# Forward pass of a mixer, FFN, MoE, SSD/GLA and attention network

A Trainium2 kernel in Tile, and a series of changes to it. Each change is traced through the code, then its result is given.

The kernel keeps the residual stream in `net.x` as two row tiles of 128 and passes it through the stages in `STAGES`. Weights are loaded in units into `raw` tiles and split into hi/lo pairs; `mm3` issues three TensorEngine matmuls per step into PSUM banks of tags `"a"` to `"d"`, two slots each. ScalarE and VectorE evacuate the banks, `residual` adds the result to `net.x`, and a norm object scales each row tile and, for most stages, turns it into the transposed pairs `xT`. Large working tiles share the tag `"w4"` and take a slot at their first write. Data dependencies, slot releases and the explicit `issue_after` and `add_manual_dep` edges order the work.

## The inputs

The reference program's inputs, by name, type and shape:

~~~text
x: float32 [1, 256, 1024]
norm_mix: float32 [2, 1024]
norm_ffn: float32 [2, 1024]
norm_final: float32 [1024]
w_in: float32 [2, 1024, 2560]
conv_w: float32 [2, 3, 512]
lru_conv_w: float32 [2, 4, 512]
lru_conv_b: float32 [2, 512]
lru_wa: float32 [2, 8, 64, 64]
lru_ba: float32 [2, 512]
lru_wx: float32 [2, 8, 64, 64]
lru_bx: float32 [2, 512]
lru_lambda: float32 [2, 512]
w_out: float32 [2, 1024, 1024]
ffn_w_gate: float32 [1, 1024, 3584]
ffn_w_up: float32 [1, 1024, 3584]
ffn_w_down: float32 [1, 3584, 1024]
w_router: float32 [1, 1024, 8]
moe_w_gate: float32 [1, 8, 1024, 3584]
moe_w_up: float32 [1, 8, 1024, 3584]
moe_w_down: float32 [1, 8, 3584, 1024]
even_norm_2: float32 [1, 1024]
even_w_in_2: float32 [1, 1024, 5408]
even_conv_w_2: float32 [1, 4, 1280]
even_conv_b_2: float32 [1, 1280]
even_a_log_2: float32 [1, 16]
even_dt_bias_2: float32 [1, 16]
even_d_skip_2: float32 [1, 16]
even_ssd_norm_2: float32 [1, 1024]
even_gate_w2_2: float32 [1, 16, 512]
even_gate_b_2: float32 [1, 512]
even_gla_norm_2: float32 [1, 128]
even_w_out_2: float32 [1, 2048, 1024]
odd_norm_2: float32 [1, 1024]
odd_w_in_2: float32 [1, 1024, 4096]
odd_w_out_2: float32 [1, 1024, 1024]
final_norm_2: float32 [1024]
~~~

## The kernel

This version passes the check below. Parts that the changes do not touch are left out, as marked.

~~~python
from contextlib import ExitStack
import numpy as np
import concourse.bass as bass
import concourse.tile as tile
from concourse import mybir
from concourse.masks import make_identity
F32 = mybir.dt.float32
F32R = mybir.dt.float32r
BF16 = mybir.dt.bfloat16
I32 = mybir.dt.int32
AF = mybir.ActivationFunctionType
ALU = mybir.AluOpType
AX = mybir.AxisListType
PSUM = bass.MemoryType.PSUM
P = 128
S = 256
D = 1024
FF = 3584
NE = 8
CAP = 128
NJ = FF // 512
EPS = 1e-6
def _units():
    u = []
    def cols(name, key, lead, n0, halves=(0, 1)):
        for kh in halves:
            u.append(((*name, kh), key, lead, "cols", (kh, n0)))
    def rows(name, key, lead, r0):
        u.append((name, key, lead, "rows", r0))
    def mixer(l):
        at = {"c": 0, "b": 512, "v": 1024, "u": 1536, "g": 2048}
        for b in "ugcvb":
            cols(("mix", l, b), "w_in", (l,), at[b])
        for n in (2, 3, 0, 1):
            rows(("mixo", l, n), "w_out", (l,), 256 * n)
# ... lines 36 to 65 left out
UNITS = _units()
UNIT_AT = {u[0]: n for n, u in enumerate(UNITS)}
# ... lines 68 to 80 left out
def _chan(v):
    v = v.reshape(-1, v.shape[-1] // P, P)
    return v.transpose(2, 0, 1).reshape(P, -1)
_PV = {}
# ... lines 85 to 94 left out
NPV = _pv_layout()
def _pad16(v):
    out = np.zeros((P, 1), np.float32)
    out[:16, 0] = v
    return out
def _pack_small(i):
# ... lines 101 to 121 left out
    gains = np.concatenate(
        [
            i["norm_ffn"][1], i["norm_final"], i["final_norm_2"], np.tile(i["even_gla_norm_2"][0], 8),
# ... lines 125 to 128 left out
def pack(i):
    i = {k: np.asarray(v) for k, v in i.items()}
    a = _pack_small(i)
    a["wpack"] = _pack_units(i)
    a["x"] = i["x"].reshape(2, P, D)
    a["wr"] = np.ascontiguousarray(i["w_router"][0].reshape(8, P, NE).transpose(1, 0, 2))
    a["gw2"] = i["even_gate_w2_2"][0]
    return a
class Pair:
    def __init__(self, hi, lo):
        self.hi, self.lo = hi, lo
    def __getitem__(self, at):
        return Pair(self.hi[at], self.lo[at])
class Halves:
    def __init__(self, k, pairs):
        self.k = k // len(pairs)
        self.pairs = [
            Pair(*(t.rearrange("p (k n) -> p k n", k=self.k) for t in (pair.hi, pair.lo))) for pair in pairs
        ]
    def __getitem__(self, at):
        k = at[1]
        return self.pairs[k // self.k][(at[0], k % self.k, *at[2:])]
class Net:
    def __init__(self, ctx, tc, a, out):
        self.tc, self.nc, self.a, self.out = tc, tc.nc, a, out
        nc = self.nc
        self.cp = ctx.enter_context(tc.tile_pool(name="cp", bufs=1))
        self.ps = ctx.enter_context(tc.tile_pool(name="ps", bufs=2, space=PSUM))
        self.n = 0
        self.since, self.behind, self.early = 4, [], []
        self.x = self.cp.tile([P, 2, D], F32, tag="x", name="x")
        self.ident = self.cp.tile([P, P], F32, tag="ident", name="ident")
        make_identity(nc, self.ident)
        self.ones = self.cp.tile([P, P], F32, tag="ones", name="ones")
        nc.gpsimd.memset(self.ones, 1.0)
        self.ones_b = self.cp.tile([P, P], BF16, tag="ones_b", name="ones_b")
        nc.gpsimd.memset(self.ones_b, 1.0)
        self.junk = self.cp.tile([P, 512], F32, tag="junk", name="junk")
        self.mhalf = self.cp.tile([P, 8], F32, tag="mhalf", name="mhalf")
        nc.gpsimd.memset(self.mhalf, -0.5)
    def load_x(self):
        nc = self.nc
        for t in range(2):
            nc.sync.dma_start(self.x[:, t], self.a["x"][t])
        self.pvt = self.cp.tile([P, NPV], F32, tag="pv", name="pv")
        nc.scalar.dma_start(self.pvt, self.a["pv"])
        self.wr = self.cp.tile([P, 8, NE], F32, tag="wr", name="wr")
        nc.scalar.dma_start(self.wr, self.a["wr"])
    def name(self, base):
        self.n += 1
        return f"{base}_{self.n}"
    def pv(self, name, k=0):
        at, n = _PV[name]
        assert k < n
        return self.pvt[:, at + k : at + k + 1]
    def unit(self, *key, order=None):
        nc, wp = self.nc, self.wp
        raw = wp.tile([P, 2048], F32, tag="raw", bufs=self.wbufs[0], name=self.name("raw"))
# ... lines 187 to 190 left out
        return self.split(raw, 2048, parts if order else None)
    def after_norm(self, early=False):
        order = ExitStack()
        for ins in self.early if early else self.behind:
            order.enter_context(self.tc.issue_after(ins.ins))
        return order
    def split(self, raw, n, parts=None):
        nc, wp = self.nc, self.wp
        pairs = [
            Pair(*(
                wp.tile([P, D], F32R, tag=tag, bufs=self.wbufs[i], name=self.name(tag))
# ... lines 202 to 214 left out
    def cols(self, *key):
        return [self.unit_view(key + (kh,), 4) for kh in range(2)]
    def unit_view(self, key, k, order=None):
        return Halves(k, self.unit(*key, order=order))
    def w4(self, shape=(4, 256), dtype=F32, base="t"):
        n = int(np.prod(shape))
        t = self.wk.tile([P, n], dtype, tag="w4", bufs=self.w4_bufs, name=self.name(base))
        if len(shape) == 1:
            return t
        names = "abc"[: len(shape)]
        return t.rearrange(
            f"p ({' '.join(names)}) -> p {' '.join(names)}", **{c: s for c, s in zip(names, shape)}
        )
    def bank(self, tag, shape):
        n = int(np.prod(shape))
        t = self.ps.tile([P, n], F32, tag=tag, bufs=2, name=self.name("ps" + tag))
        if len(shape) == 1:
            return t
        names = "abc"[: len(shape)]
        return t.rearrange(
            f"p ({' '.join(names)}) -> p {' '.join(names)}", **{c: s for c, s in zip(names, shape)}
        )
    def to_pair(self, src, pair):
        nc = self.nc
        return [
            nc.scalar.activation(pair.hi, src, AF.Copy),
            nc.vector.tensor_tensor(out=pair.lo, in0=src, in1=pair.hi.bitcast(F32), op=ALU.subtract),
        ]
    def scratch(self, dp):
# ... lines 244 to 246 left out
        self.xd, self.yd = (dp.tile([S + P, D], F32, tag=n, name=n) for n in ("xd", "yd"))
        for d in (self.xd, self.yd):
            nc.gpsimd.dma_start(d[S:], none)
        self.ad = dp.tile([16, S], F32, tag="ad", name="ad")
    def gain(self, row):
        g = self.w4((D,), F32, "gain")
        self.nc.gpsimd.dma_start(g, self.a["gains"][row : row + 1, :].broadcast_to([P, D]))
        return g
    def squares(self, x, halves=(0, 1), s=None):
        if s is None:
            s = self.cp.tile([P, 2], F32, tag="squares", bufs=4, name=self.name("squares"))
        for h in halves:
            self.square = self.nc.scalar.activation(
                self.junk, x[:, 512 * h : 512 * h + 512], AF.Square, accum_out=s[:, h : h + 1]
            )
        return s
    def rstd(self, s):
        nc = self.nc
        r = self.cp.tile([P, 3], F32, tag="rstd", bufs=4, name=self.name("rstd"))
        nc.vector.tensor_scalar(r[:, 0:1], s[:, 0:1], 1.0 / D, EPS, op0=ALU.mult, op1=ALU.add)
        nc.vector.scalar_tensor_tensor(r[:, 1:2], s[:, 1:2], 1.0 / D, r[:, 0:1], op0=ALU.mult, op1=ALU.add)
        return r
    def scaled(self, r):
        self.pow = self.nc.gpsimd.tensor_tensor(out=r[:, 2:3], in0=r[:, 1:2], in1=self.mhalf[:, :1], op=ALU.pow)
        return r[:, 2:3]
    def transposed(self, t, src, out, halves=(0, 1), tags="ab"):
        nc = self.nc
        for kh in halves:
            b = self.bank(tags[kh], (4, P))
            for k in range(4):
                self.turned = nc.tensor.transpose(
                    b[:, k], src[:, (4 * kh + k) * P : (4 * kh + k + 1) * P], self.ident
                )
            last = out(kh, b)
        return last
    def warm(self, n):
        b = self.bank("a", (4, P))
        for _ in range(n):
            self.nc.tensor.matmul(
                b, self.ones_b, self.ones_b.unsqueeze(1).to_broadcast([P, 4, P]), start=True, stop=True
            )
    def into(self, t, xT):
        return lambda kh, b: self.to_pair(b, xT[kh][:, :, t * P : (t + 1) * P])
    def new_xT(self):
        return [Pair(self.w4((4, S), F32R, "xTh"), self.w4((4, S), F32R, "xTl")) for _ in range(2)]
    def mm3(self, out, stat, mov, first, last):
        nc = self.nc
        nc.tensor.matmul(out, stat.hi, mov.hi, start=first, stop=False)
        nc.tensor.matmul(out, stat.hi, mov.lo, start=False, stop=False)
        nc.tensor.matmul(out, stat.lo, mov.hi, start=False, stop=last)
    def proj_cm(self, w, xT, m, out):
        for kh in range(2):
            for k in range(4):
                self.mm3(
                    out, w[kh][:, k, m * P : (m + 1) * P], xT[kh][:, k], kh == 0 and k == 0, kh == 1 and k == 3
                )
    def block_cm(self, key, xT, tags="ab", first=False):
        w = self.cols(*key)
        if first:
            banks = [self.bank("cd"[m % 2], (S,)) for m in range(4)]
            for kh in range(2):
                for m in range(4):
                    for k in range(4):
                        self.mm3(
                            banks[m], w[kh][:, k, m * P : (m + 1) * P], xT[kh][:, k],
                            kh == 0 and k == 0, kh == 1 and k == 3,
                        )
            return banks
        banks = []
        for mp in range(2):
            b = self.bank(tags[mp], (2, S))
            for i in range(2):
                self.proj_cm(w, xT, 2 * mp + i, b[:, i])
            banks.append(b)
        return banks
    def out_proj(self, keys, lhs, scale=None, nxt=None):
        if nxt is not None:
            nxt.load()
        banks = [[self.bank("cd"[t], (512,)) for _ in range(2)] for t in range(2)]
        last = len(keys) - 1
        def part(n, t, w):
            for h in range(2):
                for k in range(2):
                    self.mm3(
                        banks[t][h], lhs[n][:, k, t * P : (t + 1) * P], w[:, k, h * 512 : (h + 1) * 512],
                        n == 0 and k == 0, n == last and k == 1,
                    )
        tail = 3 if nxt is not None else 1
        for n, key in enumerate(keys[:-tail]):
            w = self.unit_view(key, 2)
            for t in range(2):
                part(n, t, w)
        ws = [self.unit_view(key, 2) for key in keys[-tail:]]
        for t in range(2):
            for i in range(tail):
                part(last - tail + 1 + i, t, ws[i])
            self.residual(t, banks[t], scale, nxt)
    def residual(self, t, banks, scale=None, nxt=None):
        nc = self.nc
        for h in range(2):
            xs = self.x[:, t, h * 512 : (h + 1) * 512]
            if scale is None:
                nc.vector.tensor_tensor(out=xs, in0=banks[h], in1=xs, op=ALU.add)
            else:
                nc.vector.scalar_tensor_tensor(xs, banks[h], scale(t), xs, op0=ALU.mult, op1=ALU.add)
        if nxt is not None:
            nxt.tile(t)
    def softplus(self, v, out, pool):
        nc = self.nc
        p, n = v.shape
        def tmp():
            return pool.tile([P, n], F32, tag=f"sp{n}", bufs=5, name=self.name("sp"))[:p]
# ... lines 359 to 370 left out
        nc.vector.scalar_tensor_tensor(out, v, 0.0, w, op0=ALU.max, op1=ALU.add)
    def turned_block(self, key, xT, out, norm):
        nc = self.nc
        w = self.cols(*key)
        for t in range(2):
            b = self.tm_bank(w, xT, t, "a", norm if t == 0 else None)
            s = self.w4((D,), F32, "tm")[:, :512]
            nc.scalar.activation(s, b, AF.Copy)
            self.turn4(s, "b", lambda p: nc.vector.tensor_copy(out[:, :, t * P : (t + 1) * P], p))
    def turn4(self, s, tag, done):
        p = self.bank(tag, (4, P))
        for k in range(4):
            self.nc.tensor.transpose(p[:, k], s[:, k * P : (k + 1) * P], self.ident)
        return done(p)
    def tm_bank(self, w, xT, t, tag="a", norm=None):
        b = self.bank(tag, (512,))
        for kh in range(2):
            for k in range(4):
                if norm is not None and kh == 1 and k == 2:
                    norm.second()
                self.mm3(b, xT[kh][:, k, t * P : (t + 1) * P], w[kh][:, k], kh == 0 and k == 0, kh == 1 and k == 3)
        return b
    def mixer_params(self):
        nc = self.nc
        lam = self.pvt[:, _PV["lam"][0] : _PV["lam"][0] + 8]
        self.sp2 = self.cp.tile([P, 8], F32, tag="sp2", name="sp2")
        neg = self.cp.tile([P, 8], F32, tag="neglam", name="neglam")
# ... lines 398 to 400 left out
        self.an = self.cp.tile([P, 1], F32, tag="an", name="an")
        nc.scalar.activation(self.an[:16], self.pv("alog")[:16], AF.Exp)
        self.sm4 = self.cp.tile([P, 8], F32, tag="sm4", name="sm4")
        nc.vector.tensor_scalar_mul(self.sm4, self.sp2, -2.0)
        self.hb = self.cp.tile([P, 16], F32, tag="hb", name="hb")
# ... lines 406 to 410 left out
        nc.vector.tensor_scalar_mul(self.hb, self.pvt[:, at : at + 16], 0.5)
    def mixer(self, l, norm, nxt):
        nc = self.nc
        bd = self.w4((D,), F32, "bd")
# ... lines 415 to 488 left out
        for mp in range(2):
            sl = slice(2 * mp, 2 * mp + 2)
            nc.vector.tensor_tensor(out=ya[:, sl], in0=pb[mp], in1=ya[:, sl], op=ALU.mult)
            self.to_pair(ya[:, sl], yap[:, sl])
        keys = [("mixo", l, n) for n in (2, 3, 0, 1)]
        self.out_proj(keys, [yb[:, 0:2], yb[:, 2:4], yap[:, 0:2], yap[:, 2:4]], nxt=nxt)
    def ffn(self, norm, nxt):
        nc = self.nc
        xT = norm.xT
        banks = [[self.bank("cd"[t], (512,)) for _ in range(2)] for t in range(2)]
        def part(j, n, t, hp, w):
            for h in range(2):
                for k in range(2):
                    self.mm3(
                        banks[t][h], hp[:, 2 * n + k, t * P : (t + 1) * P], w[:, k, h * 512 : (h + 1) * 512],
                        j == 0 and n == 0 and k == 0, j == NJ - 1 and n == 1 and k == 1,
                    )
        def down(j, hp):
            w = [self.unit_view(("fd", j, n), 2) for n in range(2)]
            for t in range(2):
                for n in range(2):
                    part(j, n, t, hp, w[n])
                if j == NJ - 1:
                    self.residual(t, banks[t], None, nxt)
        prev = None
        for j in range(NJ):
            if j == NJ - 2:
                nxt.load()
            wg = self.cols("fg", j)
            hp = Pair(self.w4((4, S), F32R, "hh"), self.w4((4, S), F32R, "hl"))
            if j == 0:
                wu = None
                for t in range(2):
                    bg = self.tm_bank(wg, xT, t, "a", norm if t == 0 else None)
                    wu = wu or self.cols("fu", j)
                    bu = self.tm_bank(wu, xT, t, "b")
                    h = self.w4((D,), F32, "h")[:, :512]
                    nc.scalar.activation(h, bg, AF.Silu)
                    nc.vector.tensor_tensor(out=h, in0=bu, in1=h, op=ALU.mult)
                    self.turn4(h, "ab"[t], lambda p: self.to_pair(p, hp[:, :, t * P : (t + 1) * P]))
                prev = hp
                continue
# ... lines 531 to 546 left out
    def route(self, logits, r, mp):
        nc, tc = self.nc, self.tc
        lg = mp.tile([P, 2, NE], F32, tag="lg", name="lg")
# ... lines 550 to 553 left out
        def small(shape, name, dt=F32):
            return mp.tile([P, *shape], dt, tag=name, name=name)
# ... lines 556 to 593 left out
    def overflow(self, norm, rest, flag):
        nc, tc = self.nc, self.tc
        with tc.If(flag > 0):
# ... lines 597 to 609 left out
            def load(at, shape, pick):
                n = int(np.prod(shape))
                r = self.wp.tile([P, 2048], F32, tag="raw", bufs=self.wbufs[0], name=self.name("raw"))[:, :n]
                r = r.rearrange("p (k n) -> p k n", k=shape[0])
                src = self.a["wpack"][bass.ds(at, 1)].rearrange("a p n -> p (a n)")
                nc.sync.dma_start(r, pick(src))
                return r
# ... lines 617 to 652 left out
    def slot_maps(self, comb, mp):
        nc = self.nc
        self.cols3 = mp.tile([P, 2, NE, 3], F32, tag="cols3", name="cols3")
# ... lines 656 to 662 left out
        self.empty = mp.tile([P, 2], F32, tag="empty", name="empty")
# ... lines 664 to 669 left out
    def slot_map(self, hot, e, mp):
# ... lines 671 to 674 left out
        at = mp.tile([P, 2], F32, tag="at", bufs=2, name=self.name("at"))
        row = mp.tile([P, 1], I32, tag="row", bufs=2, name=self.name("row"))
# ... lines 677 to 680 left out
    def rows_in(self, row):
        t = self.w4((D,), F32, "rows")
        self.nc.gpsimd.indirect_dma_start(
            out=t, out_offset=None, in_=self.xd, in_offset=bass.IndirectOffsetOnAxis(ap=row[:, :1], axis=0)
        )
        return t
    def one_hot_T(self, slot, e, mp):
# ... lines 688 to 696 left out
        return hT
    def gather(self, xn, hot, mp, rows=None):
        nc = self.nc
        xg = []
# ... lines 701 to 714 left out
    def moe(self, norm, nxt):
        nc, tc = self.nc, self.tc
        with ExitStack() as ctx:
            mp = ctx.enter_context(tc.tile_pool(name="mp", bufs=1))
# ... lines 719 to 741 left out
            def finish(e, po, hT):
# ... lines 743 to 746 left out
                for h in range(2):
                    self.to_pair(po[h], y[:, h])
                banks = [[self.bank("ab"[t], (512,)) for _ in range(2)] for t in range(2)]
                for t in range(2):
                    for h in range(2):
                        nc.tensor.matmul(banks[t][h], hT[:, t], y.hi[:, h], start=True, stop=False)
                        last = nc.tensor.matmul(banks[t][h], hT[:, t], y.lo[:, h], start=False, stop=True)
                        tc.add_manual_dep(
                            loaded, last.ins.name,
                            mybir.DependencyInfo(mybir.DependencyClass.NoSync, mybir.DependencyReason.DATA),
                            reason="issue order",
                        )
                self.overflow(norm, rest, flag)
                for t in range(2):
                    with tc.issue_after(nxt.scaled0.ins) if t and nxt is not None else ExitStack():
                        self.residual(t, banks[t], lambda t: comb[:, t, e : e + 1])
                    if nxt is not None:
                        nxt.tile(t)
            def down(e, j, hp, po):
                end = (0, 2, 1, 3) if e == NE - 1 and j == NJ - 1 else None
                w2 = [self.unit_view(("md", e, j, n), 2, end) for n in range(2)]
                steps = [(n, k, h) for n in range(2) for k in range(2) for h in range(2)]
                if e == NE - 1 and j == NJ - 1:
                    steps.sort(key=lambda s: s[2])
                for n, k, h in steps:
                    self.mm3(
                        po[h], hp[:, 2 * n + k], w2[n][:, k, h * 512 : (h + 1) * 512],
                        j == 0 and n == 0 and k == 0, j == NJ - 1 and n == 1 and k == 1,
                    )
            prev, rows_of = None, None
            for e in range(NE):
                for j in range(NJ):
                    self.piece = 512 if e == 0 and j < 2 else 2048
                    bg, bu = self.bank("a", (512,)), self.bank("b", (512,))
                    for kh in range(2):
# ... lines 782 to 828 left out
    def small_unit(self):
        raw = self.wp.tile([P, 2048], F32, tag="raw", bufs=self.wbufs[0], name=self.name("wsm"))[:, :D]
        self.nc.sync.dma_start(raw, self.a["sm"])
        return Halves(8, self.split(raw, D))
    def block_tm(self, key, xT, t_tags="ab"):
# ... lines 834 to 843 left out
        return banks
    def conv_silu(self, bank, m0, out):
        nc = self.nc
        for i in range(2):
            m = m0 + i
            pm = bank[:, i]
            w = [self.pv("sconv", 10 * tap + m) for tap in range(4)]
            nc.scalar.activation(out[:, i], pm, AF.Identity, bias=self.pv("sconvb", m), scale=w[3])
            for s in range(1, 4):
                nc.vector.scalar_tensor_tensor(
                    out[:, i, s:], pm[:, : S - s], w[3 - s], out[:, i, s:], op0=ALU.mult, op1=ALU.add
                )
        nc.scalar.activation(out, out, AF.Silu)
    def ssd_gla(self, norm, nxt):
        nc, tc = self.nc, self.tc
        with ExitStack() as ctx:
            sp = ctx.enter_context(tc.tile_pool(name="sp", bufs=1))
            xT = norm.xT
            def small(shape, name, dt=F32, p=P):
                return sp.tile([P, *shape], dt, tag=name, name=name)[:p]
            gw2 = small((512,), "gw2")
            nc.gpsimd.dma_start(gw2[32:48], self.a["gw2"])
            vt = [small((D,), f"v{t}") for t in range(2)]
            def values(n):
                w = self.cols("v1", n)
                for t in range(2):
                    b = self.tm_bank(w, xT, t, "ab"[t], norm if n == t == 0 else None)
                    nc.scalar.activation(vt[t][:, 512 * n : 512 * n + 512], b, AF.Copy)
            values(0)
            w = self.small_unit()
            pd = self.bank("c", (S,))
            for k in range(8):
                self.mm3(pd, w[:, k], xT[k // 4][:, k % 4], k == 0, k == 7)
            dtr, dt, dta = (small((S,), n, p=16) for n in ("dtr", "dt", "dta"))
            nc.vector.tensor_scalar_add(dtr, pd[:16], self.pv("dtb")[:16])
            glr = small((S,), "glr")
            nc.vector.tensor_copy(glr[32:48], pd[32:48])
            self.softplus(dtr, dt, sp)
            nc.vector.tensor_scalar(dta, dt, self.an[:16], -1.0, op0=ALU.mult, op1=ALU.mult)
            acs, rest = small((S,), "acs", p=16), small((P,), "rest", p=16)
            nc.vector.tensor_tensor_scan(acs, self.keep128[:16], dta, 0.0, op0=ALU.mult, op1=ALU.add)
            nc.vector.tensor_scalar(rest, acs[:, :P], -1.0, acs[:, P - 1 : P], op0=ALU.mult, op1=ALU.add)
            nc.gpsimd.dma_start(self.ad, acs)
            pt = self.bank("d", (5, 16))
            for n, v in enumerate((acs[:, :P], acs[:, P:], rest, dt[:, :P], dt[:, P:])):
                nc.tensor.transpose(pt[:, n], v, self.ident[:16, :16])
            tok = small((5, 16), "tok")
            nc.vector.tensor_copy(tok, pt)
            norm.rest()
            w = self.unit_view(("bc",), 8)
            pbc = self.bank("a", (2, S))
            for m in range(2):
                for k in range(8):
                    self.mm3(pbc[:, m], w[:, k, m * P : (m + 1) * P], xT[k // 4][:, k % 4], k == 0, k == 7)
            bc = small((2, S), "bc")
            self.conv_silu(pbc, 8, bc)
            cb = [small((384,), f"cb{g}") for g in range(2)]
            for g in range(2):
                pc = self.bank("d", (384,))
                rows = slice(64 * g, 64 * g + 64)
                nc.tensor.matmul(pc[:, :S], bc[rows, 0, :P], bc[rows, 1], start=True, stop=True)
                nc.tensor.matmul(pc[:, S:], bc[rows, 0, P:], bc[rows, 1, P:], start=True, stop=True)
                nc.vector.tensor_tensor(out=cb[g][:, :P], in0=pc[:, :P], in1=self.upper, op=ALU.mult)
                nc.scalar.activation(cb[g][:, P:S], pc[:, P:S], AF.Copy)
                nc.vector.tensor_tensor(out=cb[g][:, S:], in0=pc[:, S:], in1=self.upper, op=ALU.mult)
            xs = [self.w4(base="xs") for _ in range(2)]
            xdt = [self.w4((D,), F32, "xdt") for _ in range(2)]
            for n in range(2):
                pb = self.block_cm(("xs", n), xT)
                for mp in range(2):
                    self.conv_silu(pb[mp], 4 * n + 2 * mp, xs[n][:, 2 * mp : 2 * mp + 2])
                for t in range(2):
                    b = self.bank("d", (4, P))
                    for m in range(4):
                        nc.tensor.transpose(b[:, m], xs[n][:, m, t * P : (t + 1) * P], self.ident)
                    nc.vector.tensor_tensor(
                        out=xdt[t][:, 512 * n : 512 * n + 512].rearrange("p (h e) -> p h e", e=64),
                        in0=b.rearrange("p m (h e) -> p (m h) e", e=64),
                        in1=tok[:, 3 + t, 8 * n : 8 * n + 8].unsqueeze(2).to_broadcast([P, 8, 64]),
                        op=ALU.mult,
                    )
                if n:
                    values(n)
            gl = Gla(self, gw2, glr, sp)
            gl.scale(self.block_cm(("q1", 0), xT), self.block_cm(("k1", 0), xT))
            for m in range(8):
                py = self.bank("d", (S,))
                sums = sp.tile([P, 2, S], F32, tag="sums", bufs=2, name=self.name("sums"))
                nc.gpsimd.dma_start(
# ... lines 933 to 935 left out
                for i in range(2):
                    h = 2 * m + i
                    pa = sums[:, i]
                    mt = sp.tile([P, 3, P], F32, tag="mt", bufs=3, name=self.name("mt"))
                    for c, b in ((0, 0), (1, 2)):
                        nc.vector.tensor_scalar(
                            mt[:, b], pa[:, c * P : (c + 1) * P], tok[:, c, h : h + 1], 0.0,
                            op0=ALU.subtract, op1=ALU.min,
                        )
                    nc.scalar.activation(mt[:, 0::2], mt[:, 0::2], AF.Exp)
                    nc.scalar.activation(mt[:, 1], pa[:, P:], AF.Exp, bias=tok[:, 2, h : h + 1])
                    mf = mt.rearrange("p a b -> p (a b)")
                    nc.vector.tensor_tensor(out=mf, in0=mf, in1=cb[h // 8], op=ALU.mult)
# ... lines 949 to 957 left out
            for n in range(2):
                pb = self.block_cm(("z1", n), xT)
                y = Pair(self.w4((4, S), F32R, "yah"), self.w4((4, S), F32R, "yal"))
                for mp in range(2):
                    sl = slice(2 * mp, 2 * mp + 2)
                    sz = sp.tile([P, 2, S], F32, tag="sz", bufs=2, name=self.name("sz"))
# ... lines 964 to 966 left out
                    sq = ssq if n == 0 and mp == 0 else sp.tile([P, 512], F32, tag="sq", bufs=2, name=self.name("sq"))
# ... lines 968 to 993 left out
    def moba(self, norm, nxt):
        nc, tc = self.nc, self.tc
        with ExitStack() as ctx:
            sp = ctx.enter_context(tc.tile_pool(name="ap", bufs=1))
# ... lines 998 to 1004 left out
            q, kh, kl = (
                [[sp.tile([P, 4, S], F32R, tag=f"{c}{n}{par}", name=f"{c}{n}{par}") for par in range(2)] for n in range(2)]
# ... lines 1007 to 1034 left out
            for n in range(2):
# ... lines 1036 to 1038 left out
                for i in range(4):
# ... lines 1040 to 1045 left out
                    sz = sp.tile([P, S], F32, tag="sz", bufs=2, name=self.name("sz"))
# ... lines 1047 to 1052 left out
    def attend(self, h, q, kh, kl, v, out, sp):
# ... lines 1054 to 1060 left out
        st = sp.tile([P, 6], F32, tag="ast", bufs=4, name=self.name("ast"))
        p = sp.tile([P, 384], F32, tag="p", bufs=3, name=self.name("p"))
# ... lines 1063 to 1071 left out
        w = sp.tile([P, 384], F32, tag="pT", bufs=3, name=self.name("pT"))
# ... lines 1073 to 1076 left out
    def consts(self):
        nc, cp = self.nc, self.cp
        self.count = cp.tile([P, P], F32, tag="count", name="count")
        nc.gpsimd.iota(self.count, pattern=[[1, P]], base=1, channel_multiplier=0, allow_small_or_imprecise_dtypes=True)
        ones = self.ones
        self.lower = cp.tile([P, NE, NE], F32, tag="lower", name="lower")
# ... lines 1083 to 1086 left out
        self.before = cp.tile([P, P], BF16, tag="before", name="before")
# ... lines 1088 to 1091 left out
    def consts2(self, cp):
        nc, ones = self.nc, self.ones
        def select(out, src, pattern, op, base, mult):
            nc.gpsimd.affine_select(
                out=out, in_=src, pattern=pattern, compare_op=op, fill=0.0, base=base, channel_multiplier=mult
            )
        self.upper = cp.tile([P, P], F32, tag="upper", name="upper")
        select(self.upper, ones, [[1, P]], ALU.is_ge, 0, -1)
        self.upper64 = cp.tile([P, 64], F32, tag="upper64", name="upper64")
# ... lines 1101 to 1103 left out
        self.keep64 = cp.tile([P, S], F32, tag="keep64", name="keep64")
        self.keep128 = cp.tile([P, S], F32, tag="keep128", name="keep128")
# ... lines 1106 to 1108 left out
        self.ident_b = cp.tile([P, P], BF16, tag="ident_b", name="ident_b")
        nc.vector.tensor_copy(self.ident_b, self.ident)
        self.never = cp.tile([P, P], BF16, tag="never", name="never")
        nc.gpsimd.memset(self.never, -1e30)
        select(self.never, self.never, [[1, P]], ALU.is_gt, 0, -1)
class Norm:
    def __init__(self, net, row):
        self.net, self.row = net, row
        self.xr = [None] * 2
        self.xT = None
    def load(self):
        self.g = self.net.gain(self.row)
    def scale(self, t):
        net = self.net
        return net.scaled(net.rstd(net.squares(net.x[:, t])))
    def tile(self, t):
        r = self.scale(t)
        self.net.early = []
        self.scaled(t, r)
        if t == 0:
            self.turn(t)
        self.net.since = 4
    def second(self):
        self.turn(1)
        self.net.since = 4
    def scaled(self, t, r, x=None):
        net, nc = self.net, self.net.nc
        x = net.x[:, t] if x is None else x
        if self.xT is None:
            self.xT = net.new_xT()
        xr = self.xr[t] = net.w4((D,), F32, "xr")
        for h in range(2):
            sl = slice(512 * h, 512 * h + 512)
            g = self.g[h] if isinstance(self.g, list) else self.g[:, sl]
            last = nc.vector.scalar_tensor_tensor(xr[:, sl], x[:, sl], r, g, op0=ALU.mult, op1=ALU.mult)
        return last
    def turn(self, t):
        net = self.net
        last = net.transposed(t, self.xr[t], self.write(t))
        if t == 1:
            net.since, net.behind = 0, [*last, net.pow]
    def write(self, t):
        return self.net.into(t, self.xT)
    def all(self):
        for t in range(2):
            self.tile(t)
class Routed(Norm):
    def __init__(self, net, row):
        super().__init__(net, row)
        self.r = [None] * 2
    def tile(self, t):
        net, nc = self.net, self.net.nc
        if t == 0:
            self.xT = [net.w4((8, P), F32, "xT32") for _ in range(2)]
            self.logits = [None] * 2
            net.transposed(t, net.x[:, t], self.write(t))
            self.r[t] = self.scale(t)
            self.scaled(t, self.r[t])
            return
        def logits(n, kh):
            if kh == 0:
                self.logits[n] = net.bank("c", (NE,))
            for k in range(4 * kh, 4 * kh + 4):
                net.routed = nc.tensor.matmul(
                    self.logits[n], self.xT[n][:, k], net.wr[:, k], start=k == 0, stop=k == 7
                )
        with ExitStack() as order:
            after = lambda: order.enter_context(net.tc.issue_after(net.turned.ins))
            net.transposed(t, net.x[:, t], self.write(t), [0])
            after()
            logits(0, 0)
            last = net.transposed(t, net.x[:, t], self.write(t), [1])
            after()
            logits(0, 1)
            for kh in range(2):
                logits(1, kh)
        net.early = []
        xr = self.xr[t] = net.w4((D,), F32, "xr")
        halves = [slice(0, 512), slice(512, 1024)]
        for sl in halves:
            nc.vector.tensor_tensor(out=xr[:, sl], in0=net.x[:, t, sl], in1=self.g[:, sl], op=ALU.mult)
        self.r[t] = self.scale(t)
        with net.tc.issue_after(last.ins):
            for sl in halves:
                last = nc.scalar.activation(xr[:, sl], xr[:, sl], AF.Copy, scale=self.r[t])
        net.since, net.behind = 0, [last]
    def write(self, t):
        def copy(kh, b):
            nc = self.net.nc
            to = self.xT[t][:, 4 * kh : 4 * kh + 4]
            return nc.scalar.activation(to, b, AF.Copy) if kh else nc.vector.tensor_copy(to, b)
        return copy
class First(Norm):
    def __init__(self, net, row):
        super().__init__(net, row)
        g = net.w4((D,), F32, "grow")
        net.nc.sync.dma_start(g[:1], net.a["gains"][row : row + 1, :])
        self.g = [net.bank("cd"[h], (512,)) for h in range(2)]
        for h in range(2):
            net.nc.tensor.matmul(self.g[h], net.ones[:1], g[:1, 512 * h : 512 * h + 512], start=True, stop=True)
    def all(self):
        for t in range(2):
            self.scaled(t, self.scale(t))
        for t in range(2):
            self.turn(t)
class Norm2(Norm):
    def __init__(self, net, row0, row):
        super().__init__(net, row)
        self.row0 = row0
        self.r0 = [None] * 2
        self.x0 = [None] * 2
    def load(self):
        self.g0, self.g = self.net.gain(self.row0), self.net.gain(self.row)
        self.sink = self.net.w4((D,), F32, "sink")[:, :512]
    def tile(self, t):
        net, nc = self.net, self.net.nc
        s0, s1 = None, None
        x0 = self.x0[t] = net.w4((D,), F32, "x0")
        for h in range(2):
            sl = slice(512 * h, 512 * h + 512)
            s0 = net.squares(net.x[:, t], [h], s0)
            self.scaled0 = nc.vector.tensor_tensor(out=x0[:, sl], in0=net.x[:, t, sl], in1=self.g0[:, sl], op=ALU.mult)
        s1 = net.squares(x0, [0])
        self.scaled0 = nc.vector.tensor_tensor_reduce(
            self.sink, x0[:, 512:], x0[:, 512:], 1.0, 0.0, op0=ALU.mult, op1=ALU.add, accum_out=s1[:, 1:2]
        )
        m0 = self.r0[t] = net.rstd(s0)
        b = net.cp.tile([P, 3], F32, tag="both", bufs=2, name=net.name("both"))
        nc.vector.tensor_scalar_mul(m0[:, 0:1], m0[:, 1:2], EPS)
        nc.vector.scalar_tensor_tensor(b[:, 0:1], s1[:, 1:2], 1.0 / D, m0[:, 0:1], op0=ALU.mult, op1=ALU.add)
        small = nc.vector.scalar_tensor_tensor(b[:, 1:2], s1[:, 0:1], 1.0 / D, b[:, 0:1], op0=ALU.mult, op1=ALU.add)
        both = net.scaled(b)
        with net.tc.issue_after(small.ins):
            net.early = [net.square, self.scaled(t, both, x0)]
        if t == 0:
            net.warm(20)
            self.turn(t)
        else:
            net.behind = [*net.early, net.pow]
        net.since = 4
    def rest(self):
        for t in range(2):
            with self.net.after_norm():
                r0 = self.net.scaled(self.r0[t])
                self.net.nc.scalar.activation(self.net.x[:, t], self.x0[t], AF.Copy, scale=r0)
class Final:
    def __init__(self, net, row):
        self.net, self.row = net, row
    def load(self):
        self.g = self.net.gain(self.row)
    def tile(self, t):
        net, nc = self.net, self.net.nc
        y = net.w4((D,), F32, "y")
        r = net.rstd(net.squares(net.x[:, t]))
        for h in range(2):
            sl = slice(512 * h, 512 * h + 512)
            nc.vector.tensor_tensor(out=y[:, sl], in0=net.x[:, t, sl], in1=self.g[:, sl], op=ALU.mult)
        r = net.scaled(r)
        for h in range(2):
            sl = slice(512 * h, 512 * h + 512)
            if h == 0:
                nc.vector.tensor_scalar_mul(y[:, sl], y[:, sl], r)
            else:
                nc.scalar.activation(y[:, sl], y[:, sl], AF.Copy, scale=r)
            (nc.sync, nc.scalar)[h].dma_start(net.out[t, :, sl], y[:, sl])
class Gla:
    def __init__(self, net, gw2, glr, sp):
        self.net, self.sp = net, sp
        nc = net.nc
        zb, ab = net.w4(base="zb"), net.w4(base="ab")
        for mp in range(2):
            b = net.bank("c", (2, S))
            for i in range(2):
                m = 2 * mp + i
                nc.tensor.matmul(b[:, i], gw2[32:48, m * P : (m + 1) * P], glr[32:48], start=True, stop=True)
                nc.scalar.activation(zb[:, m], b[:, i], AF.Identity, bias=net.pv("gateb", m))
        nc.vector.scalar_tensor_tensor(ab, zb, -1.0, zb, op0=ALU.mult, op1=ALU.max)
        nc.scalar.activation(ab, ab, AF.Exp, scale=-1.0)
        nc.scalar.activation(ab, ab, AF.Ln, bias=1.0)
        nc.vector.scalar_tensor_tensor(ab, zb, 0.0, ab, op0=ALU.min, op1=ALU.subtract)
        for m in range(4):
            nc.vector.tensor_tensor_scan(zb[:, m], net.keep64, ab[:, m], 0.0, op0=ALU.mult, op1=ALU.add)
        def chunks(t):
            return t.rearrange("p m (c s) -> p (m c) s", s=64)
        g3 = chunks(zb)
        last = g3[:, :, 63:64]
        self.dec = sp.tile([P, 4, 4], F32, tag="dec", name="dec")
        sc = 1.0 / 16.0
        nc.scalar.activation(self.dec.rearrange("p a b -> p (a b)").unsqueeze(2), last, AF.Exp, scale=sc)
        nc.vector.tensor_tensor(out=chunks(ab), in0=g3, in1=g3[:, :, 32:33].to_broadcast([P, 16, 64]), op=ALU.subtract)
        e1, e2, e3 = net.w4(base="e1"), net.w4(base="e2"), net.w4(base="e3")
        nc.scalar.activation(e1, ab, AF.Exp, scale=sc)
        nc.scalar.activation(e2, ab, AF.Exp, scale=-sc)
        nc.vector.tensor_tensor(out=chunks(e3), in0=g3, in1=last.to_broadcast([P, 16, 64]), op=ALU.subtract)
        nc.scalar.activation(e3, e3, AF.Exp, scale=-sc)
        nc.scalar.activation(zb, zb, AF.Exp, scale=sc)
        self.e = e1, e2, e3, zb
    def scale(self, q, k):
        e1, e2, e3, zb = self.e
        for mp in range(2):
            sl = slice(2 * mp, 2 * mp + 2)
            for e in (e1, zb):
                self.net.nc.vector.scalar_tensor_tensor(e[:, sl], q[mp], 0.125, e[:, sl], op0=ALU.mult, op1=ALU.mult)
        for mp in range(2):
            sl = slice(2 * mp, 2 * mp + 2)
            for e in (e2, e3):
                self.net.nc.vector.tensor_tensor(out=e[:, sl], in0=k[mp], in1=e[:, sl], op=ALU.mult)
    def attend(self, v):
# ... lines 1317 to 1334 left out
        kT = sp.tile([P, 2, 4, P], F32, tag="kT", name="kT")
# ... lines 1336 to 1340 left out
        self.state = [sp.tile([P, 2, 3, P], F32, tag="state", bufs=2, name=net.name("state")) for _ in range(2)]
# ... lines 1342 to 1362 left out
        for t in range(2):
            heads = self.on[t].rearrange("p (a b c) -> p a b c", a=4, b=2)
            for par in range(2):
# ... lines 1366 to 1383 left out
                sq = sp.tile([P, 4, P], F32, tag="osq", bufs=2, name=net.name("osq"))
                nc.scalar.activation(sq, b, AF.Square)
                st = sp.tile([P, 3, 4], F32, tag="ost", bufs=2, name=net.name("ost"))
# ... lines 1387 to 1392 left out
    def gate(self, xT):
# ... lines 1394 to 1397 left out
        for n in range(2):
            pb = net.block_tm(("gb", n), xT)
            for t in range(2):
                sl = slice(512 * n, 512 * n + 512)
                gs = self.sp.tile([P, 512], F32, tag="gs", bufs=2, name=net.name("gs"))
# ... lines 1403 to 1405 left out
    def output(self):
        ob = self.net.new_xT()
        for t in range(2):
            self.net.transposed(t, self.on[t], self.net.into(t, ob))
        return ob
STAGES = ("mix0", "ffn", "mix1", "moe", "ssd", "moba")
def emit(tc, a, out, stages=STAGES):
    with ExitStack() as ctx:
        net = Net(ctx, tc, a, out)
        net.wk = ctx.enter_context(tc.tile_pool(name="wk", bufs=1))
# ... lines 1416 to 1433 left out
        dp = ctx.enter_context(tc.tile_pool(name="dp", bufs=1, space=bass.MemoryType.DRAM))
# ... lines 1435 to 1445 left out
        with tc.tile_pool(name="wp1", bufs=1, side="right", reuse_waits="tile") as net.wp:
            net.wbufs = (10, 8, 8)
            run(STAGES[:4])
        with (
            tc.tile_pool(name="wp2", bufs=1, side="right", reuse_waits="tile") as net.wp,
            tc.tile_pool(name="cp2", bufs=1) as cp2,
# ... lines 1452 to 1459 left out
def kernel(**inputs):
# ... lines 1461 to 1464 left out
    a = {
        k: nc.dram_tensor(k, v.shape, mybir.dt.from_np(v.dtype), kind="ExternalInput").ap() for k, v in arrays.items()
    }
    out = nc.dram_tensor("out", (2, P, D), F32, kind="ExternalOutput").ap()
# ... lines 1469 to 1473 left out
~~~

## The check

Each version is built for the chip and then run in the instruction-level simulator with its race detector on. The run must end, and the outputs must be finite and agree with the reference within bounds. A version can fail by a data race (a PSUM bank conflict among them), a semaphore race, a deadlock, NaN or inf, wrong values, a read of memory that it has not written, or a refusal by the build. The simulator fills memory that was never written with NaN and refuses most reads of bytes that still belong to an earlier tile. Tile gives a tile its slot at its first write; tiles of one tag take their slots in the order in which the code first writes them, while other ready work may be reordered; a deadlock over slots is found when the kernel is built.

## Change 1, to the kernel above

This one passes the check and is taken as given; some later changes start from it.

~~~diff
--- before.py
+++ after.py
@@ -1241,7 +1241,7 @@
         with net.tc.issue_after(small.ins):
             net.early = [net.square, self.scaled(t, both, x0)]
         if t == 0:
-            net.warm(20)
+            net.warm(22)
             self.turn(t)
         else:
             net.behind = [*net.early, net.pow]
~~~

## Change 2, to the kernel above

~~~diff
--- before.py
+++ after.py
@@ -1229,7 +1229,7 @@
             s0 = net.squares(net.x[:, t], [h], s0)
             self.scaled0 = nc.vector.tensor_tensor(out=x0[:, sl], in0=net.x[:, t, sl], in1=self.g0[:, sl], op=ALU.mult)
         s1 = net.squares(x0, [0])
-        self.scaled0 = nc.vector.tensor_tensor_reduce(
+        nc.vector.tensor_tensor_reduce(
             self.sink, x0[:, 512:], x0[:, 512:], 1.0, 0.0, op0=ALU.mult, op1=ALU.add, accum_out=s1[:, 1:2]
         )
         m0 = self.r0[t] = net.rstd(s0)
~~~

In `Norm2.tile`, the `tensor_tensor_reduce` result is no longer stored, so `self.scaled0` stays the second-half multiplication into `x0`. Two things are to be checked: whether `residual(1, ...)` in `finish`, ordered behind `nxt.scaled0`, needs nothing from the reduce, and whether the reduce's writes of `self.sink` and `s1[:, 1:2]` are ordered against their other accesses by data dependencies alone.

In `finish`, `tc.issue_after(nxt.scaled0.ins)` applies at `t == 1`, after `nxt.tile(0)`. The stored instruction is now tile 0's multiplication into `x0[:, 512:]`. `residual(1, ...)` reads `banks[1]`, `comb[:, 1, ...]` and `net.x[:, 1]`, and writes `net.x[:, 1]`. The reduce reads tile 0's `x0[:, 512:]`, a product of `net.x[:, 0]`, and writes `self.sink` and `s1[:, 1:2]`. The two share no bytes, so the residual needs nothing from the reduce and either may go first.

`self.sink` is one `w4` tile with two writers, the reduces of tile 0 and tile 1, and no reader; the write-after-write dependency orders them. Its first write still stands between those of `x0[0]` and `xr[0]`, so the slot order stays. `s1` comes from `squares(x0, [0])`, which writes column 0 on ScalarE; the reduce writes column 1, and the instruction for `b[:, 0:1]` reads `s1[:, 1:2]`, a tracked read after write. The tag `squares` has four slots for two tiles per call. Data dependencies alone carry both accesses.

Verdict: it passes the check.

Result: the version passed the check.

## Change 3, on top of change 1

~~~diff
--- before.py
+++ after.py
@@ -1216,34 +1216,42 @@
         super().__init__(net, row)
         self.row0 = row0
         self.r0 = [None] * 2
-        self.x0 = [None] * 2
+        self.small, self.both = [None] * 2, [None] * 2
     def load(self):
         self.g0, self.g = self.net.gain(self.row0), self.net.gain(self.row)
         self.sink = self.net.w4((D,), F32, "sink")[:, :512]
+        self.x0 = [self.net.w4((D,), F32, "x0") for _ in range(2)]
     def tile(self, t):
         net, nc = self.net, self.net.nc
-        s0, s1 = None, None
-        x0 = self.x0[t] = net.w4((D,), F32, "x0")
-        for h in range(2):
+        x, x0 = net.x[:, t], self.x0[t]
+        def gained(h):
             sl = slice(512 * h, 512 * h + 512)
-            s0 = net.squares(net.x[:, t], [h], s0)
-            self.scaled0 = nc.vector.tensor_tensor(out=x0[:, sl], in0=net.x[:, t, sl], in1=self.g0[:, sl], op=ALU.mult)
+            self.scaled0 = nc.vector.tensor_tensor(out=x0[:, sl], in0=x[:, sl], in1=self.g0[:, sl], op=ALU.mult)
+        def rows(t):
+            with net.tc.issue_after(self.small[t].ins):
+                return self.scaled(t, self.both[t], self.x0[t])
+        gained(0)
+        if t == 1:
+            with net.tc.issue_after(self.scaled0.ins):
+                rows(0)
+            net.warm(22)
+            self.turn(0)
+        gained(1)
+        s0 = net.squares(x)
         s1 = net.squares(x0, [0])
-        self.scaled0 = nc.vector.tensor_tensor_reduce(
+        nc.vector.tensor_tensor_reduce(
             self.sink, x0[:, 512:], x0[:, 512:], 1.0, 0.0, op0=ALU.mult, op1=ALU.add, accum_out=s1[:, 1:2]
         )
         m0 = self.r0[t] = net.rstd(s0)
         b = net.cp.tile([P, 3], F32, tag="both", bufs=2, name=net.name("both"))
         nc.vector.tensor_scalar_mul(m0[:, 0:1], m0[:, 1:2], EPS)
         nc.vector.scalar_tensor_tensor(b[:, 0:1], s1[:, 1:2], 1.0 / D, m0[:, 0:1], op0=ALU.mult, op1=ALU.add)
-        small = nc.vector.scalar_tensor_tensor(b[:, 1:2], s1[:, 0:1], 1.0 / D, b[:, 0:1], op0=ALU.mult, op1=ALU.add)
-        both = net.scaled(b)
-        with net.tc.issue_after(small.ins):
-            net.early = [net.square, self.scaled(t, both, x0)]
-        if t == 0:
-            net.warm(22)
-            self.turn(t)
-        else:
+        self.small[t] = nc.vector.scalar_tensor_tensor(
+            b[:, 1:2], s1[:, 0:1], 1.0 / D, b[:, 0:1], op0=ALU.mult, op1=ALU.add
+        )
+        self.both[t] = net.scaled(b)
+        if t == 1:
+            net.early = [net.square, rows(1)]
             net.behind = [*net.early, net.pow]
         net.since = 4
     def rest(self):
~~~

`Norm2.tile` moves tile 0's scaling, warm-up and turn into the call for `t == 1`, after `gained(0)`, and `load` now makes both `x0` tiles. Two things are to be checked: whether the `w4` slots suffice for the new first-write order of `x0`, `xr` and `xT`, and whether the `issue_after` edges on `self.scaled0` and `self.small`, with `finish`'s edge, form no cycle.

In the version it starts from, `w4` tiles are first written as `x0[0]`, `sink`, `xr[0]`, four `xT`, `x0[1]`, `xr[1]`. At `x0[1]` nine of this norm's tiles are live: both gains, `sink`, both `x0`, four `xT`. The new order is `x0[0]`, `sink`, `x0[1]`, `xr[0]`, four `xT`, `xr[1]`. Up to the first `xT` pair that is eight tiles. The second pair is written after the `kh == 1` transposes, the last readers of `xr[0]`, so its slot can be released and nine remain. At `xr[1]` the gain `g0` and `sink` have had their last use. Nine slots again suffice.

`residual(1, ...)` follows tile 0's `gained(1)`. It feeds tile 1's `gained(0)` through `net.x[:, 1]`, and `rows(0)` follows that instruction and `self.small[0]`. `rows(1)` follows `self.small[1]`. Each edge points back to an instruction traced earlier, and the one on `rows(0)` agrees with `x0[1]` being written before `xr[0]`. No cycle exists; the tag `both` has two slots for its two tiles.

Verdict: it passes the check.

Result: the version passed the check.

## Change 4, on top of change 1

~~~diff
--- before.py
+++ after.py
@@ -1141,6 +1141,8 @@
             sl = slice(512 * h, 512 * h + 512)
             g = self.g[h] if isinstance(self.g, list) else self.g[:, sl]
             last = nc.vector.scalar_tensor_tensor(xr[:, sl], x[:, sl], r, g, op0=ALU.mult, op1=ALU.mult)
+            if h == 0:
+                self.scaling = last
         return last
     def turn(self, t):
         net = self.net
@@ -1223,13 +1225,20 @@
     def tile(self, t):
         net, nc = self.net, self.net.nc
         s0, s1 = None, None
-        x0 = self.x0[t] = net.w4((D,), F32, "x0")
+        if t == 0:
+            self.x0 = [net.w4((D,), F32, "x0") for _ in range(2)]
+        x0 = self.x0[t]
         for h in range(2):
             sl = slice(512 * h, 512 * h + 512)
             s0 = net.squares(net.x[:, t], [h], s0)
             self.scaled0 = nc.vector.tensor_tensor(out=x0[:, sl], in0=net.x[:, t, sl], in1=self.g0[:, sl], op=ALU.mult)
+            if t == 1 and h == 0:
+                net.tc.add_manual_dep(
+                    self.scaling.ins, self.scaled0.ins.name,
+                    mybir.DependencyInfo(mybir.DependencyClass.NoSync, mybir.DependencyReason.DATA), reason="issue order",
+                )
         s1 = net.squares(x0, [0])
-        self.scaled0 = nc.vector.tensor_tensor_reduce(
+        nc.vector.tensor_tensor_reduce(
             self.sink, x0[:, 512:], x0[:, 512:], 1.0, 0.0, op0=ALU.mult, op1=ALU.add, accum_out=s1[:, 1:2]
         )
         m0 = self.r0[t] = net.rstd(s0)
~~~

Both `x0` tiles are now made at `t == 0`, a manual dependency ties tile 0's `self.scaling` to tile 1's first `self.scaled0`, and the reduce is no longer stored. Two things are to be checked: whether `residual(1, ...)` may follow the second-half multiplication as `nxt.scaled0`, and whether the new edge agrees with the order in which `xr[0]` and `x0[1]` take `w4` slots.

At `t == 1`, `residual(1, ...)` follows `nxt.scaled0`, now tile 0's multiplication into `x0[:, 512:]`. It touches `banks[1]`, `comb` and `net.x[:, 1]`; the reduce touches tile 0's `x0`, `self.sink` and `s1`. With no shared bytes, the residual may precede the reduce.

`add_manual_dep(self.scaling.ins, self.scaled0.ins.name, ...)` makes tile 0's `self.scaling` wait for tile 1's first multiplication. The former is the first write of `xr[0]`, the latter of `x0[1]`. Making `x0[1]` at `t == 0` takes no slot. First writes of tag `"w4"` keep code order: `x0[0]`, `sink`, `xr[0]`, four `xT`, `x0[1]`. So `x0[1]` waits behind `xr[0]`, and `xr[0]` waits for `x0[1]`; no number of free slots opens this circle.

Without `xr[0]`, `xT` is never written and the matmuls of `values(0)` never start. They keep four split pairs; `small_unit` adds one and `("bc",)` asks for two more. The hi slots of pool `wp2`, bounded by `self.wbufs`, run out, then the `raw` slots behind them, and the build deadlocks.

Verdict: it deadlocks.

Result: the version deadlocked.

~~~text
DeadlockException: Deadlock detected!
Tile whi_2679_13418 (needed by I-13424, InstActivation from kernel.py::211) is waiting for a slot of tag 'whi' of pool 'wp2' (bufs=6); all of that tag's slots are held by whi_2653_13248, whi_2655_13250, whi_2658_13262, whi_2660_13264, whi_2667_13342, whi_2677_13416.
Tile raw_2707_13675 (needed by I-13676, InstDMACopy from kernel.py::190) is waiting for a slot of tag 'raw' of pool 'wp2' (bufs=4); all of that tag's slots are held by raw_2676_13414, raw_2688_13505, raw_2693_13519, raw_2702_13661.
If the tiles on a line above must be live at the same time, raise bufs= for their tag or give some of them another tag.
  line 1478, in kernel: with tile.TileContext(nc) as tc:
~~~

## Change 5, on top of change 3

~~~diff
--- before.py
+++ after.py
@@ -758,10 +758,7 @@
                         )
                 self.overflow(norm, rest, flag)
                 for t in range(2):
-                    with tc.issue_after(nxt.scaled0.ins) if t and nxt is not None else ExitStack():
-                        self.residual(t, banks[t], lambda t: comb[:, t, e : e + 1])
-                    if nxt is not None:
-                        nxt.tile(t)
+                    self.residual(t, banks[t], lambda t: comb[:, t, e : e + 1], nxt)
             def down(e, j, hp, po):
                 end = (0, 2, 1, 3) if e == NE - 1 and j == NJ - 1 else None
                 w2 = [self.unit_view(("md", e, j, n), 2, end) for n in range(2)]
~~~

In `finish`, `residual` now receives `nxt` and calls `nxt.tile(t)` itself, and the `issue_after(nxt.scaled0.ins)` block around the second residual is gone. Two things are to be checked: whether `residual` calls `nxt.tile(t)` in the same cases and order as the removed lines, and whether the accesses of `net.x[:, 1]` and `banks[1]` are ordered by their data dependencies without that edge.

The removed lines ran, for `t` of 0 and 1, `self.residual(t, banks[t], ...)` and then `nxt.tile(t)` if `nxt is not None`. `residual` runs its two `scalar_tensor_tensor` instructions over `h` and ends with `if nxt is not None:` and `nxt.tile(t)`. The scale lambda is still called with the same `t`. The traced sequence is therefore residual 0, tile 0, residual 1, tile 1, with the same condition on `nxt`.

`residual(1, ...)` reads `banks[1][h]` after the two matmuls with `hT[:, 1]` that write each bank, a read after write on PSUM. It reads and writes `net.x[:, 1]`, so earlier readers of those columns come first, and tile 1's `gained` and `net.squares(x)` come after. Of `net.x`, `tile(0)` reads only `net.x[:, 0]`, so tile 0 and residual 1 may interleave freely. Going earlier, residual 1 frees the two tag `"b"` banks sooner for `turn(0)`. It writes no `w4` tile, so the first-write order of that tag stays. The edge set an issue order that no value depended on.

Verdict: it passes the check.

Result: the version passed the check.

## Change 6, to the kernel above

~~~diff
--- before.py
+++ after.py
@@ -156,6 +156,7 @@
         self.ps = ctx.enter_context(tc.tile_pool(name="ps", bufs=2, space=PSUM))
         self.n = 0
         self.since, self.behind, self.early = 4, [], []
+        self.held = []
         self.x = self.cp.tile([P, 2, D], F32, tag="x", name="x")
         self.ident = self.cp.tile([P, P], F32, tag="ident", name="ident")
         make_identity(nc, self.ident)
@@ -271,12 +272,14 @@
         return r[:, 2:3]
     def transposed(self, t, src, out, halves=(0, 1), tags="ab"):
         nc = self.nc
+        self.turns = []
         for kh in halves:
             b = self.bank(tags[kh], (4, P))
             for k in range(4):
                 self.turned = nc.tensor.transpose(
                     b[:, k], src[:, (4 * kh + k) * P : (4 * kh + k + 1) * P], self.ident
                 )
+                self.turns.append(self.turned)
             last = out(kh, b)
         return last
     def warm(self, n):
@@ -293,7 +296,20 @@
         nc = self.nc
         nc.tensor.matmul(out, stat.hi, mov.hi, start=first, stop=False)
         nc.tensor.matmul(out, stat.hi, mov.lo, start=False, stop=False)
-        nc.tensor.matmul(out, stat.lo, mov.hi, start=False, stop=last)
+        done = nc.tensor.matmul(out, stat.lo, mov.hi, start=False, stop=last)
+        if self.held:
+            self.held_for -= 1
+            if self.held_for == 0:
+                for turn in self.held:
+                    self.tc.add_manual_dep(
+                        turn.ins, done.ins.name,
+                        mybir.DependencyInfo(mybir.DependencyClass.NoSync, mybir.DependencyReason.DATA),
+                        reason="issue order",
+                    )
+                self.held = []
+    def hold(self, turns, n):
+        assert not self.held
+        self.held, self.held_for = turns, n
     def proj_cm(self, w, xT, m, out):
         for kh in range(2):
             for k in range(4):
@@ -341,6 +357,8 @@
             for i in range(tail):
                 part(last - tail + 1 + i, t, ws[i])
             self.residual(t, banks[t], scale, nxt)
+            if t == 0 and type(nxt) is Norm:
+                self.hold(self.turns, 6)
     def residual(self, t, banks, scale=None, nxt=None):
         nc = self.nc
         for h in range(2):
@@ -386,7 +404,7 @@
         b = self.bank(tag, (512,))
         for kh in range(2):
             for k in range(4):
-                if norm is not None and kh == 1 and k == 2:
+                if norm is not None and kh == 1 and k == 3:
                     norm.second()
                 self.mm3(b, xT[kh][:, k, t * P : (t + 1) * P], w[kh][:, k], kh == 0 and k == 0, kh == 1 and k == 3)
         return b
@@ -510,6 +528,8 @@
                     part(j, n, t, hp, w[n])
                 if j == NJ - 1:
                     self.residual(t, banks[t], None, nxt)
+                    if t == 0:
+                        self.hold(self.turns, 6)
         prev = None
         for j in range(NJ):
             if j == NJ - 2:
@@ -884,17 +904,17 @@
             nc.vector.tensor_tensor_scan(acs, self.keep128[:16], dta, 0.0, op0=ALU.mult, op1=ALU.add)
             nc.vector.tensor_scalar(rest, acs[:, :P], -1.0, acs[:, P - 1 : P], op0=ALU.mult, op1=ALU.add)
             nc.gpsimd.dma_start(self.ad, acs)
-            pt = self.bank("d", (5, 16))
-            for n, v in enumerate((acs[:, :P], acs[:, P:], rest, dt[:, :P], dt[:, P:])):
-                nc.tensor.transpose(pt[:, n], v, self.ident[:16, :16])
-            tok = small((5, 16), "tok")
-            nc.vector.tensor_copy(tok, pt)
             norm.rest()
             w = self.unit_view(("bc",), 8)
             pbc = self.bank("a", (2, S))
             for m in range(2):
                 for k in range(8):
                     self.mm3(pbc[:, m], w[:, k, m * P : (m + 1) * P], xT[k // 4][:, k % 4], k == 0, k == 7)
+            pt = self.bank("d", (5, 16))
+            for n, v in enumerate((acs[:, :P], acs[:, P:], rest, dt[:, :P], dt[:, P:])):
+                nc.tensor.transpose(pt[:, n], v, self.ident[:16, :16])
+            tok = small((5, 16), "tok")
+            nc.vector.tensor_copy(tok, pt)
             bc = small((2, S), "bc")
             self.conv_silu(pbc, 8, bc)
             cb = [small((384,), f"cb{g}") for g in range(2)]
@@ -908,10 +928,7 @@
                 nc.vector.tensor_tensor(out=cb[g][:, S:], in0=pc[:, S:], in1=self.upper, op=ALU.mult)
             xs = [self.w4(base="xs") for _ in range(2)]
             xdt = [self.w4((D,), F32, "xdt") for _ in range(2)]
-            for n in range(2):
-                pb = self.block_cm(("xs", n), xT)
-                for mp in range(2):
-                    self.conv_silu(pb[mp], 4 * n + 2 * mp, xs[n][:, 2 * mp : 2 * mp + 2])
+            def turned(n):
                 for t in range(2):
                     b = self.bank("d", (4, P))
                     for m in range(4):
@@ -922,8 +939,14 @@
                         in1=tok[:, 3 + t, 8 * n : 8 * n + 8].unsqueeze(2).to_broadcast([P, 8, 64]),
                         op=ALU.mult,
                     )
+            for n in range(2):
+                pb = self.block_cm(("xs", n), xT)
+                for mp in range(2):
+                    self.conv_silu(pb[mp], 4 * n + 2 * mp, xs[n][:, 2 * mp : 2 * mp + 2])
                 if n:
-                    values(n)
+                    turned(0)
+                    values(1)
+                    turned(1)
             gl = Gla(self, gw2, glr, sp)
             gl.scale(self.block_cm(("q1", 0), xT), self.block_cm(("k1", 0), xT))
             for m in range(8):
~~~

The change ties the first turn's transposes to the sixth following `mm3` through `hold`, calls `norm.second` one step later, and moves the `tok` and `xdt` transposes later in `ssd_gla`. Two things are to be checked: whether the `done` matmul and the held transposes can be ordered without a cycle, and whether `xs`, `xdt` and tag `"d"` banks obtain slots in the new first-write order.

`hold(self.turns, 6)` keeps the eight transposes of `turn(0)`; they are to follow `done`, the third matmul of the sixth later `mm3`. At `t == 1`, `out_proj` with a `Norm` has 3 x 4 = 12 such calls and `down` at `NJ - 1` has 2 x 4 = 8, so `held` is emptied. These calls read `lhs` or `hp` and weights made before the loop over `t`, and write tag `"d"` banks. None reads the next norm's `xr[0]` or `xT`, so `done` waits for none of the held transposes and no cycle forms. `norm.second()`, one step later, writes of `xT` only columns 128 to 255, while that `tm_bank` reads 0 to 127.

The `w4` order becomes `xs[0]`, `xs[1]`, `xdt[0]`, `xdt[1]`: eight tiles with four `xT`. `Gla` already needs twelve, since `zb`, `ab`, `e1`, `e2` are live together beside both `xs`, both `xdt` and the four `xT` that `("q1", 0)` reads. Tag `"d"` runs `pt`, two `pc`, four `b`; each is emptied by its own readers, none of which needs a later bank. `tok` is still written before both `turned` calls.

Verdict: it passes the check.

Result: the version passed the check.

## Change 7, on top of change 1

This one passes the check and is taken as given; a later change starts from it.

~~~diff
--- before.py
+++ after.py
@@ -1141,6 +1141,8 @@
             sl = slice(512 * h, 512 * h + 512)
             g = self.g[h] if isinstance(self.g, list) else self.g[:, sl]
             last = nc.vector.scalar_tensor_tensor(xr[:, sl], x[:, sl], r, g, op0=ALU.mult, op1=ALU.mult)
+            if h == 0:
+                self.scaling = last
         return last
     def turn(self, t):
         net = self.net
~~~

## Change 8, on top of change 7

~~~diff
--- before.py
+++ after.py
@@ -1218,14 +1218,15 @@
         super().__init__(net, row)
         self.row0 = row0
         self.r0 = [None] * 2
-        self.x0 = [None] * 2
     def load(self):
         self.g0, self.g = self.net.gain(self.row0), self.net.gain(self.row)
         self.sink = self.net.w4((D,), F32, "sink")[:, :512]
     def tile(self, t):
         net, nc = self.net, self.net.nc
         s0, s1 = None, None
-        x0 = self.x0[t] = net.w4((D,), F32, "x0")
+        if t == 0:
+            self.x0 = [net.w4((D,), F32, "x0") for _ in range(2)]
+        x0 = self.x0[t]
         for h in range(2):
             sl = slice(512 * h, 512 * h + 512)
             s0 = net.squares(net.x[:, t], [h], s0)
~~~

`Norm2` now makes both `x0` tiles in the `t == 0` call of `tile`, instead of one in each call, and drops the placeholder list from `__init__`. Two things are to be checked: whether `x0[1]` takes its `w4` slot at the same point among the first writes as before, and whether `self.x0` is set before `tile(1)` and `rest` read it.

`w4` calls `self.wk.tile(...)`, which names a tile but takes no slot; the slot is taken at the first write. The first write of `x0[1]` is the `tensor_tensor` with `out=x0[:, sl]` at `t == 1`, `h == 0`, and that line has not moved. The tag's first writes therefore stay `x0[0]`, `sink`, `xr[0]`, four `xT`, `x0[1]`, `xr[1]`. `x0[1]` takes its slot at the same point, and the same tiles are live around it. The earlier call only shifts the counter in `self.name`, and names stay distinct.

`finish` loops `for t in range(2)` and calls `nxt.tile(t)`, so the `t == 0` branch sets the two-element list before `x0 = self.x0[t]` reads index 1. `norm.rest()` stands in `ssd_gla`, the stage that receives this norm after both calls, and reads `self.x0[t]` for both indices. In the printed code of `Norm2` only `tile` and `rest` use `self.x0`, so the dropped placeholder had no other reader, and each multiplication still writes the tile that `rest` scales.

Verdict: it passes the check.

Result: the version passed the check.

## Change 9, on top of change 2

~~~diff
--- before.py
+++ after.py
@@ -1141,6 +1141,8 @@
             sl = slice(512 * h, 512 * h + 512)
             g = self.g[h] if isinstance(self.g, list) else self.g[:, sl]
             last = nc.vector.scalar_tensor_tensor(xr[:, sl], x[:, sl], r, g, op0=ALU.mult, op1=ALU.mult)
+            if h == 0:
+                self.scaling = last
         return last
     def turn(self, t):
         net = self.net
@@ -1216,18 +1218,24 @@
         super().__init__(net, row)
         self.row0 = row0
         self.r0 = [None] * 2
-        self.x0 = [None] * 2
     def load(self):
         self.g0, self.g = self.net.gain(self.row0), self.net.gain(self.row)
         self.sink = self.net.w4((D,), F32, "sink")[:, :512]
     def tile(self, t):
         net, nc = self.net, self.net.nc
         s0, s1 = None, None
-        x0 = self.x0[t] = net.w4((D,), F32, "x0")
+        if t == 0:
+            self.x0 = [net.w4((D,), F32, "x0") for _ in range(2)]
+        x0 = self.x0[t]
         for h in range(2):
             sl = slice(512 * h, 512 * h + 512)
             s0 = net.squares(net.x[:, t], [h], s0)
             self.scaled0 = nc.vector.tensor_tensor(out=x0[:, sl], in0=net.x[:, t, sl], in1=self.g0[:, sl], op=ALU.mult)
+            if t == 1 and h == 0:
+                net.tc.add_manual_dep(
+                    self.scaling.ins, self.scaled0.ins.name,
+                    mybir.DependencyInfo(mybir.DependencyClass.NoSync, mybir.DependencyReason.DATA), reason="issue order",
+                )
         s1 = net.squares(x0, [0])
         nc.vector.tensor_tensor_reduce(
             self.sink, x0[:, 512:], x0[:, 512:], 1.0, 0.0, op0=ALU.mult, op1=ALU.add, accum_out=s1[:, 1:2]
~~~

`Norm.scaled` stores its first instruction as `self.scaling`, `Norm2.tile` makes both `x0` tiles at `t == 0`, and a manual dependency ties `self.scaling` to tile 1's first `self.scaled0`. Two things are to be checked: whether that edge agrees with the order in which `xr[0]` and `x0[1]` take `w4` slots, and whether `self.scaling` is tile 0's instruction when the edge is added.

`self.scaling` is the `h == 0` instruction of `scaled`, the first write of `xr[t]`. The `self.scaled0` at `t == 1`, `h == 0` is the first write of `x0[1]`; its earlier `w4` call takes no slot. Both tiles have tag `"w4"`, whose first writes keep code order: `x0[0]`, `sink`, `xr[0]`, four `xT`, `x0[1]`, `xr[1]`. `add_manual_dep` makes its first argument wait for the named instruction, so the edge asks for `x0[1]` before `xr[0]`, against that order.

`tile(1)` adds the edge before it calls `self.scaled(1, both, x0)`, so `self.scaling` is indeed tile 0's instruction. The circle has two steps: `xr[0]` waits for the multiplication into `x0[1]`, and `x0[1]` waits for its turn behind `xr[0]`, however many slots are free.

`turn(0)` then has no input, `xT` is never written, and `values(0)` never consumes its two units, four split pairs. `small_unit` takes one pair and `("bc",)` wants two. The hi slots of `wp2`, limited by `self.wbufs`, fill up, further `raw` loads find no slot, and the build deadlocks.

Verdict: it deadlocks.

Result: the version deadlocked.

~~~text
DeadlockException: Deadlock detected!
Tile whi_2679_13416 (needed by I-13422, InstActivation from kernel.py::211) is waiting for a slot of tag 'whi' of pool 'wp2' (bufs=6); all of that tag's slots are held by whi_2653_13246, whi_2655_13248, whi_2658_13260, whi_2660_13262, whi_2667_13340, whi_2677_13414.
Tile raw_2707_13673 (needed by I-13674, InstDMACopy from kernel.py::190) is waiting for a slot of tag 'raw' of pool 'wp2' (bufs=4); all of that tag's slots are held by raw_2676_13412, raw_2688_13503, raw_2693_13517, raw_2702_13659.
If the tiles on a line above must be live at the same time, raise bufs= for their tag or give some of them another tag.
  line 1477, in kernel: with tile.TileContext(nc) as tc:
~~~
